# A change to a kernel

A Trainium2 kernel in raw Bass. Each change is traced through the code before it is run; then its result is given, and at the end why.

## The inputs

From the reference program:

~~~python
D_MODEL = 1024
BATCH = 1
SEQ = 256
DEPTH = 1
SSM_EXPAND = 1
D_INNER = SSM_EXPAND * D_MODEL
SSM_HEAD_DIM = 64
SSM_HEADS = D_INNER // SSM_HEAD_DIM
SSM_GROUPS = 4
D_STATE = 128
CONV_K = 4
CONV_DIM = D_INNER + 2 * SSM_GROUPS * D_STATE
SSD_CHUNK = 128
DT_MIN = 1e-3
DT_MAX = 1e-1
NSA_HEAD_DIM = 64
NSA_HEADS = D_MODEL // NSA_HEAD_DIM
NSA_GROUPS = 4
NSA_REP = NSA_HEADS // NSA_GROUPS
NSA_WIDTH = NSA_HEADS * NSA_HEAD_DIM
NSA_KV_WIDTH = NSA_GROUPS * NSA_HEAD_DIM
CMP_BLOCK = 32
CMP_STRIDE = 16
CMP_HIDDEN = 2 * NSA_HEAD_DIM
SEL_BLOCK = 64
SEL_TOPN = 8
WINDOW = 256
Q_BLOCK = 64
N_EXPERTS = 32
TOP_K = 4
D_EXPERT = D_MODEL
SWIGLU_ALPHA = 1.702
SWIGLU_LIMIT = 7.0
NORM_EPS = 1e-5
IN_WIDTHS = (
    D_INNER,
    CONV_DIM,
    SSM_HEADS,
    NSA_WIDTH,
    NSA_KV_WIDTH, NSA_KV_WIDTH,
    NSA_KV_WIDTH, NSA_KV_WIDTH,
    NSA_KV_WIDTH, NSA_KV_WIDTH,
    3 * NSA_HEADS,
    2 * D_MODEL,
)
IN_DIM = int(sum(IN_WIDTHS))
~~~

The reference program's inputs, by name, type and shape:

~~~text
x: float32 [1, 256, 1024]
mix_norm_w: float32 [1, 1024]
w_in: float32 [1, 1024, 7744]
conv_w: float32 [1, 4, 2048]
conv_b: float32 [1, 2048]
dt_bias: float32 [1, 16]
a_log: float32 [1, 16]
d_skip: float32 [1, 16]
ssm_norm_w: float32 [1, 1024]
cmp_pos_k: float32 [1, 32, 64]
cmp_w1_k: float32 [1, 2048, 128]
cmp_w2_k: float32 [1, 128, 64]
cmp_pos_v: float32 [1, 32, 64]
cmp_w1_v: float32 [1, 2048, 128]
cmp_w2_v: float32 [1, 128, 64]
w_branch_ssm: float32 [1, 1024, 1024]
w_branch_nsa: float32 [1, 1024, 1024]
w_out: float32 [1, 1024, 1024]
ffn_norm_w: float32 [1, 1024]
router_w: float32 [1, 1024, 32]
router_b: float32 [1, 32]
w_gate_up: float32 [1, 32, 1024, 2048]
b_gate_up: float32 [1, 32, 2048]
w_down: float32 [1, 32, 1024, 1024]
b_down: float32 [1, 32, 1024]
final_norm_w: float32 [1024]
~~~

## The kernel

This version passes the check below. Parts that the changes do not touch are left out, as marked.

~~~python
from contextlib import ExitStack
import concourse.bass as bass
from concourse import mybir
F32 = mybir.dt.float32
I32 = mybir.dt.int32
U32 = mybir.dt.uint32
F32R = mybir.dt.float32r
BF16 = mybir.dt.bfloat16
ALU = mybir.AluOpType
ACT = mybir.ActivationFunctionType
AX = mybir.AxisListType
P = 128
D = 1024
SEQ = 256
T = SEQ // P
KT = D // P
HEADS = 16
GROUPS = 4
REP = HEADS // GROUPS
DH = 64
CMP_BLOCK, CMP_STRIDE = 32, 16
NCMP = (SEQ - CMP_BLOCK) // CMP_STRIDE + 1
EXPERTS = 32
TOPK = 4
EPS = 1e-5
NEG = -1e30
CAP = 64
RING = 12
STREAM = 4
SPLITS = 3
SLOT = 2048
BIG = 2 * SLOT
SLOTS = 8
GU_U, DN_U = 4, 2
PAIR = 2 * (GU_U + DN_U)
PERIOD = 2 * PAIR
ONCE = SLOTS
FIRST_SLOT = (0, 1, 2, ONCE)
LOOP_SLOT = tuple((n + 3) % SLOTS for n in range(PERIOD))
OFF_Z, OFF_XBC, OFF_DT, OFF_Q = 0, 1024, 3072, 3088
OFF_KC, OFF_VC, OFF_KS, OFF_VS, OFF_KW, OFF_VW = 4112, 4368, 4624, 4880, 5136, 5392
OFF_NG, OFF_MG = 5648, 5696
UNITS = ([("xbc", m) for m in range(8)] + [("small", 0), ("kc", 0), ("vc", 0), ("ks", 0), ("kw", 0),
# ... lines 44 to 46 left out
NU = len(UNITS)
SPLIT_UNITS = [u for u, (kind, _) in enumerate(UNITS) if kind not in ("w1k", "w1v")]
POOL_UNITS = [u for n, u in enumerate(SPLIT_UNITS) if UNITS[u][0] in ("mg", "bs")]
def token_order():
    u = {x: n for n, x in enumerate(UNITS)}
    out = []
    def unit(kind, m=0):
        out.extend([("H", u[(kind, m)]), ("P", u[(kind, m)])])
    for m in range(8):
# ... lines 56 to 121 left out
    first, last = out.index(("GR", 0)), out.index(("PT", 15))
# ... lines 123 to 132 left out
TOKENS = token_order()
def hybrid_block(nc, x, mix_norm_w, w_in, conv_w, conv_b, dt_bias, a_log, d_skip, ssm_norm_w,
# ... lines 135 to 137 left out
    with ExitStack() as ctx:
        def sb(name, shape, dt=F32):
            return ctx.enter_context(nc.sbuf_tensor(name, shape, dt))
        def sem(name):
            return ctx.enter_context(nc.semaphore(name))
        def part(t, off, *dims):
            n = 1
            for d in dims:
                n *= d
            names = "abcde"[:len(dims)]
            rank = len(t.shape) - 1
            flat = t[:] if rank == 1 else t[:].rearrange(
                "p " + " ".join("wxyz"[:rank]) + " -> p (" + " ".join("wxyz"[:rank]) + ")")
            v = flat[:, off:off + n]
            if len(dims) == 1:
                return v
            return v.rearrange("p (" + " ".join(names) + ") -> p " + " ".join(names),
                               **{c: d for c, d in zip(names[1:], dims[1:])})
        def at_place(name, shape, place, dt=F32R):
            return nc.alloc_sbuf_tensor_at(name, shape, dt, offset=place)
        ring_at = -(-nc.sbuf_base // 32) * 32
        ring = sb("ring", [P, RING, SLOT])
        X = sb("X", [P, T, D])
        ht_at = -(-nc.sbuf_base // 32) * 32
        HT = sb("HT", [P, KT, SEQ])
        xc_at = -(-nc.sbuf_base // 32) * 32
        XC = sb("XC", [P, 16, SEQ])
        yv_at = -(-nc.sbuf_base // 32) * 32
        YV = sb("YV", [P, 8, SEQ])
        zs_at = -(-nc.sbuf_base // 32) * 32
        ZS = sb("ZS", [P, 8, SEQ])
        xdt_at = -(-nc.sbuf_base // 32) * 32
        XDT = sb("XDT", [P, 3 * D])
        ST = sb("ST", [P, D])
        E = sb("E", [P, 2, 512])
        ec_at = -(-nc.sbuf_base // 32) * 32
        EC = sb("EC", [P, 2, 512])
        CTE = sb("CTE", [P, 2, 512])
        TH = sb("TH", [P, 2, 512])
        VT = sb("VT", [P, 2, T, 256])
        GM = sb("GM", [P, 2, P])
        qt_at = -(-nc.sbuf_base // 32) * 32
        QT = sb("QT", [P, 8, SEQ])
        kd_at = -(-nc.sbuf_base // 32) * 32
        KD = sb("KD", [P, 2, GROUPS, SEQ])
        pr_at = -(-nc.sbuf_base // 32) * 32
        PR = sb("PR", [P, P])
        PC = sb("PC", [P, P])
        PH = sb("PH", [P, 96])
        IDN = sb("IDN", [P, P])
        UPP = sb("UPP", [P, P])
        UST = sb("UST", [P, P])
        ONE = sb("ONE", [P, P])
        ONE16 = sb("ONE16", [P, P], BF16)
        CM = sb("CM", [P, 256])
        CMC = sb("CMC", [P, T, 16])
        IOI = sb("IOI", [P, P], I32)
        IOT = sb("IOT", [P, P])
        EIO = sb("EIO", [P, EXPERTS])
        TH3 = sb("TH3", [P, 3])
        HM = sb("HM", [P, 8])
        W2K = sb("W2K", [P, 2, DH])
        W2V = sb("W2V", [P, DH])
        DTB = sb("DTB", [P, HEADS])
        ALG = sb("ALG", [P, HEADS])
        DCOL = sb("DCOL", [P, 8])
        RB = sb("RB", [P, EXPERTS])
        SM = sb("SM", [P, T, 64])
        DT = sb("DT", [P, 8, T, HEADS])
        ADT = sb("ADT", [P, T, HEADS])
        CS = sb("CS", [P, T, HEADS])
        DE = sb("DE", [P, HEADS])
        NG = sb("NG", [P, T, 48])
        ss = sb("ss", [P, 8])
        HID = sb("HID", [P, 2, GROUPS, 16])
        BDK = sb("BDK", [P, GROUPS, 2, 16])
        AMX = sb("AMX", [P, 3, 4, 4])
        OHE = sb("OHE", [P, 2, CAP], BF16)
        slot_at = [ring_at + 4 * SLOT * i for i in range(RING)]
        HTL = at_place("HTL", [P, KT, SEQ], slot_at[STREAM])
        OTL = at_place("OTL", [P, KT, SEQ], slot_at[STREAM + 1])
        WH = [at_place(f"WH{i}", [P, SLOT], slot_at[STREAM + 2 + 2 * i]) for i in range(SPLITS)]
        WL = [at_place(f"WL{i}", [P, SLOT], slot_at[STREAM + 3 + 2 * i]) for i in range(SPLITS)]
        MTL = at_place("MTL", [P, KT, SEQ], qt_at)
        HTH = at_place("HTH", [P, KT, SEQ], ht_at)
        OTH = at_place("OTH", [P, KT, SEQ], zs_at)
        YSH = at_place("YSH", [P, KT, SEQ], ec_at)
        YSL = at_place("YSL", [P, KT, SEQ], yv_at)
        HTHF, HTLF, OTHF, YSHF = [t[:].bitcast(F32) for t in (HTH, HTL, OTH, YSH)]
        WHF = [t[:].bitcast(F32) for t in WH]
        places = [at_place("slot0", [P, BIG], xdt_at + 4 * D, F32)[:],
                  at_place("slot1", [P, BIG], ec_at, F32)[:]]
        places += [part(ring, i * SLOT, BIG) for i in (4, 2, 8, 0, 10, 6)]
        places += [at_place("once", [P, BIG], xc_at + 4 * 2048, F32)[:]]
        VBD = part(ST, 0, 2, 8, DH)
        PCS = part(E, 0, T, HEADS, 16)
        PCT = part(E, 512, T, 2, P)
        CSR = part(EC, 512, 512)
        BTK = part(ZS, 0, GROUPS, P)
        HIDT = part(ST, 0, 5, P)
        KCP = EC[:].rearrange("p h (m j) -> p h m j", j=8)
        VCP = CTE[:].rearrange("p h (m j) -> p h m j", j=8)
        CST = part(GM, 0, 6, T, HEADS)
        RW_ = part(GM, 0, KT, EXPERTS)
        HVR = part(CTE, 0, 2, 2, REP, 16)
        KC2 = part(ZS, 0, GROUPS, SEQ)
        VC2 = part(ZS, 1024, GROUPS, SEQ)
        HN = part(ZS, 0, T, D)
        OT = part(ZS, 0, 8, SEQ)
        GA = part(XC, 0, T, 2048)
        SQ = EC
        SP = [part(XDT, 0, 2, 2, 256), part(XDT, 1024, 2, 2, 256), part(TH, 0, 2, 2, 256)]
        PTS = part(XDT, 2048, 2, 512)
        MG = GA[:, :, 0:D]
        H2 = part(XC, 0, T, D)
        H2T = part(XC, 2048, KT, SEQ)
        WFF = part(YV, 0, D)
        WFN = part(KD, 1024, D)
        BGF = [part(KD, 1024, D), part(YV, 1024, D)]
        BG3 = at_place("BG3", [P, 2048], kd_at, BF16)[:]
        UST16 = at_place("UST16", [P, P], pr_at + 4 * 64, BF16)[:]
        IDB = part(PR, 0, EXPERTS)
        WFC = part(PR, 32, KT)
        XTS = part(ZS, 0, KT, 2, CAP)
        SGA = part(ZS, 1024, 512)
        GBU = part(ZS, 1536, 512)
        LBU = part(HT, 0, 512)
        ABU = part(HT, 512, 512)
        ATS = part(HT, 1024, 4, P)
        YSB = part(HT, 1536, 512)
        CTS = part(QT, 0, 2, T, P)
        SPR = part(QT, 512, T, 2, CAP)
        CPR = part(QT, 768, T, 2, P)
        C2 = part(QT, 1408, 2, T, 2)
        SLT = part(QT, 1424, T, EXPERTS)
        CWP = part(QT, 1488, T, 2, CAP)
        CW = CWP[:, :, 0, 0:EXPERTS]
        MSK = at_place("MSK", [P, T, EXPERTS], qt_at + 4 * 1744, BF16)[:]
        MFAR = part(XDT, 768, T, EXPERTS)
        junk = part(XDT, 832, 4)
        LG = part(QT, 1808, T, EXPERTS)
# ... lines 279 to 281 left out
        RT = part(XDT, 512, 16, T, 8)
        SQX = part(XC, 2048, T, D)
        SQJ = part(XDT, 0, T, 256)
        RJ = part(ring, 0, T, D)
        IX8 = sb("IX8", [P, T, 8], U32)
        RCI = sb("RCI", [P, 1], I32)
        psum = ctx.enter_context(nc.psum_tensor("psum", [P, 8, 512], F32))
        ring_full = [sem(f"ring_full{i}") for i in range(STREAM)]
        slot_full = [sem(f"slot_full{i}") for i in range(SLOTS + 1)]
        unit_done = sem("unit_done")
        x_in = [sem(f"x_in{t}") for t in range(T)]
        wl_pool = sem("wl_pool")
# ... lines 294 to 333 left out
        def slot_view(u, *dims):
            return part(ring, (u % STREAM) * SLOT, *dims)
        def bank(b, *dims, off=0):
            n = 1
            for d in dims:
                n *= d
            v = psum[:, b, off:off + n]
            if len(dims) == 1:
                return v
            names = "abcde"[:len(dims)]
            return v.rearrange("p (" + " ".join(names) + ") -> p " + " ".join(names),
                               **{c: d for c, d in zip(names[1:], dims[1:])})
        NORM_BANKS = (3, 5, 6, 7)
        at_unit = {x: n for n, x in enumerate(UNITS)}
        def taken(eng, kind, m=0):
            u = at_unit[(kind, m)]
            eng.wait_ge(proj_free[bank_of[u]], freed[u] + 1)
        def low_ready(eng, i):
            u = SPLIT_UNITS[i]
            done = [w for w in SPLIT_UNITS[:i + 1] if (w in POOL_UNITS) == (u in POOL_UNITS)]
            eng.wait_ge(wl_pool if u in POOL_UNITS else wl_ready, len(done))
        class Own:
            def __init__(self, eng, s):
                self.eng, self.s, self.n = eng, s, 0
            def mark(self, ins):
                self.n += 1
                ins.then_inc(self.s, 1)
            def settle(self):
                self.eng.wait_ge(self.s, self.n)
        EX4 = EXPERTS // 4
        def units_to(pair, n):
            return pair * PAIR + (NU + GU_U + n)
        def loop_loads(i, pos):
            slot = LOOP_SLOT[pos]
            before = LOOP_SLOT[:pos].count(slot) + FIRST_SLOT.count(slot)
            return i * (16 * LOOP_SLOT.count(slot)) + 16 * (before + 1)
        def rounds(eng):
            eng.wait_ge(round_ready, 1)
            return eng.value_load(RCI[0:1, 0:1], min_val=EX4 - 1, max_val=4 * EX4 - 1)
        block = ctx.enter_context(nc.Block())
        @block.sync
        def _(sp):
            for t in range(T):
                sp.dma_start(X[:, t], x[0, P * t:P * t + P]).then_inc(x_in[t], 16)
            def w_cols(w, c0, n):
                return w[0, :, c0:c0 + n].rearrange("(k p) n -> p k n", p=P)
            first = {"z": OFF_Z, "xbc": OFF_XBC, "q": OFF_Q, "kc": OFF_KC, "vc": OFF_VC, "ks": OFF_KS,
                     "vs": OFF_VS, "kw": OFF_KW, "vw": OFF_VW, "mg": OFF_MG}
            for u, (kind, m) in enumerate(UNITS):
                if u == STREAM:
# ... lines 384 to 386 left out
                    for hh in range(2):
                        sp.dma_start(DCOL[64 * hh:64 * hh + 64, :], dcol[hh].partition_broadcast(64),
                                     allow_slow_non_contiguous=True).then_inc(small_in, 16)
                    sp.dma_start(W2K[:, 0], cmp_w2_k[0]).then_inc(small_in, 16)
                    sp.dma_start(W2K[:, 1], cmp_w2_k[0]).then_inc(small_in, 16)
                    sp.dma_start(W2V[:], cmp_w2_v[0]).then_inc(small_in, 16)
                    sp.dma_start(RB[:], router_b[0].partition_broadcast(P)).then_inc(small_in, 16)
                if u >= STREAM:
                    if u - STREAM in SPLIT_UNITS:
                        low_ready(sp, SPLIT_UNITS.index(u - STREAM))
                    else:
                        sp.wait_ge(unit_done, u - STREAM + 1)
                full = ring_full[u % STREAM]
                if kind == "small":
                    v = slot_view(u, KT, 64)
                    sp.dma_start(v[:, :, 0:16], w_cols(w_in, OFF_DT, 16)).then_inc(full, 16)
                    sp.dma_start(v[:, :, 16:64], w_cols(w_in, OFF_NG, 48)).then_inc(full, 16)
                elif kind in ("w1k", "w1v"):
                    w1 = cmp_w1_k if kind == "w1k" else cmp_w1_v
                    sp.dma_start(slot_view(u, 16, P), w1[0].rearrange("(k p) n -> p k n", p=P)).then_inc(full, 16)
                else:
                    w = {"bs": w_branch_ssm, "bn": w_branch_nsa, "wo": w_out}.get(kind, w_in)
                    sp.dma_start(slot_view(u, KT, 256), w_cols(w, first.get(kind, 0) + 256 * m, 256)
                                 ).then_inc(full, 16)
            def load_gu(e, j, slot):
                src = w_gate_up[0, e, 256 * j:256 * j + 256, :].rearrange("(p k) n -> p (k n)", k=2)
                sp.dma_start(places[slot], src).then_inc(slot_full[slot], 16)
            def load_dn(e, j, slot):
                src = w_down[0, e, 512 * j:512 * j + 512, :].rearrange("(p k) n -> p (k n)", k=4)
                sp.dma_start(places[slot], src).then_inc(slot_full[slot], 16)
            def load_at(pos, e, nxt, slot):
                h, n = pos // PAIR, pos % PAIR
                if n < 4:
                    load_gu(e + (2 * h + 1), n, slot)
                elif n < 6:
                    load_dn(e + 2 * h, n - 4, slot)
                elif n < 10:
                    load_gu(nxt if h else e + 2, n - 6, slot)
                else:
                    load_dn(e + (2 * h + 1), n - 10, slot)
            def first_load(n):
                if n < GU_U:
                    load_gu(0, n, FIRST_SLOT[n])
                else:
                    load_at(n - GU_U, 0, 4, LOOP_SLOT[n - GU_U])
            sp.wait_ge(pv_read, 16)
            first_load(0)
            sp.wait_ge(unit_done, at_unit[("bs", 3)] + 1)
            first_load(1)
            sp.wait_ge(unit_done, at_unit[("bn", 3)] + 1)
            first_load(2)
            low_ready(sp, len(SPLIT_UNITS) - 3)
            low_ready(sp, len(SPLIT_UNITS) - 2)
            first_load(4)
            sp.wait_ge(unit_done, at_unit[("wo", 1)] + 1)
            first_load(5)
            low_ready(sp, len(SPLIT_UNITS) - 4)
            low_ready(sp, len(SPLIT_UNITS) - 1)
            first_load(6)
            sp.wait_ge(unit_done, at_unit[("wo", 2)] + 1)
            first_load(7)
            sp.wait_ge(unit_done, NU)
            first_load(8)
            sp.wait_ge(bias_ready, 1)
            sp.wait_ge(rt_full, 1)
            sp.wait_ge(h2_ready, 4)
            first_load(3)
            for n in range(9, GU_U + PERIOD):
                before = max(q for q in range(n) if (FIRST_SLOT + LOOP_SLOT)[q] == (FIRST_SLOT + LOOP_SLOT)[n])
                sp.wait_ge(unit_done, NU + before + 1)
                first_load(n)
            last = rounds(sp)
            with sp.Fori(1, last) as i:
                for pos in range(PERIOD):
                    sp.wait_ge(unit_done, units_to(i * 2, pos - SLOTS + 1))
                    load_at(pos, (i % EX4) * 4, ((i + 1) % EX4) * 4, LOOP_SLOT[pos])
            for n, pos in enumerate((*range(PAIR + 6), PERIOD - 2, PERIOD - 1)):
                sp.wait_ge(unit_done, units_to(last * 2, n - SLOTS + 1))
                load_at(pos, EXPERTS - 4, 0, LOOP_SLOT[n])
            for t in range(T):
                sp.wait_ge(norm_ready, t + 1)
                sp.dma_start(out[0, P * t:P * t + P], RJ[:, t]).then_inc(stored, 16)
            sp.wait_ge(stored, 16 * T)
        @block.gpsimd
        def _(pool):
# ... lines 472 to 582 left out
            for m in range(4):
                cols = slice(256 * m, 256 * m + 256)
                pool.wait_ge(x2_ready, m + 1 if m < 3 else 5)
                g.tensor_tensor(H2[:, :, cols], X[:, :, cols], WFF[:, cols].unsqueeze(1).to_broadcast([P, T, 256]),
                                ALU.mult).then_inc(h2_ready, 1)
            pool.wait_ge(unit_done, NU)
            pool.wait_ge(h2_ready, 4)
            for r in (32, 96):
# ... lines 591 to 596 left out
        def _(pe):
            mm = nc.tensor.matmul
            def tr(o, i):
                return nc.tensor.transpose(o, i, IDN[:, :])
            pe.wait_ge(const_done, 1)
            pe.wait_ge(rows_in, 16 * 6)
            tr(bank(4, P), PR[:]).then_inc(par_full, 1)
            for b in range(4):
                for kk in range(2):
# ... lines 606 to 611 left out
            def half_unit(u, half):
# ... lines 613 to 646 left out
                if half == 1:
                    ins.then_inc(unit_done, 1)
                elif u == at_unit[("wo", 3)]:
                    ins.then_inc(wo_half, 1)
            def router(m, t):
                for kk in range(2):
                    ins = mm(bank(5 + t, EXPERTS), H2T[:, 2 * m + kk, P * t:P * t + P], RW_[:, 2 * m + kk],
                             start=(m == 0 and kk == 0), stop=(m == 3 and kk == 1))
                return ins
            for kind, k in TOKENS:
# ... lines 657 to 660 left out
                elif kind == "S1":
# ... lines 662 to 664 left out
                    mm(bank(4, 16, off=16), UPP[:], ADT[:, 1], start=True, stop=True)
                    mm(bank(4, 16, off=32), ONE[:], ADT[:, 0], start=True, stop=True).then_inc(s1_full, 1)
                elif kind == "XT":
                    c, half = k // 2, k % 2
# ... lines 669 to 680 left out
                elif kind == "HID":
# ... lines 682 to 684 left out
                    for j in range(16):
                        for kv, src in ((0, KCP), (1, VCP)):
# ... lines 687 to 689 left out
                            if j == 15:
                                ins.then_inc(unit_done, 1)
                elif kind == "HT":
                    pe.wait_ge(hid_act, 1)
                    tr(bank(7, P, off=P), HIDT[:, 4]).then_inc(hid_full, 1)
                elif kind == "K2":
                    pe.wait_ge(hid_ready, 1)
                    mm(bank(7, 64, off=256), W2K[:].rearrange("p a b -> p (a b)"),
                       HID[:, 0].rearrange("p a b -> p (a b)"), start=True, stop=True).then_inc(k2_full, 1)
                elif kind == "V2":
                    pe.wait_ge(hvr_ready, 1)
# ... lines 701 to 705 left out
                elif kind == "A":
# ... lines 707 to 717 left out
                    mm(bank(4, P), XC[:, 8 + gr, P * c:P * c + P], XC[:, 12 + gr, P * c:P * c + P],
                       start=True, stop=True).then_inc(a_full, 1)
                elif kind == "ST":
                    pe.wait_ge(xde_ready, k + 1)
# ... lines 722 to 753 left out
                elif kind == "GN":
# ... lines 755 to 760 left out
                    mm(o, ONE[:], SQ[:, k % 2, 0:SEQ], start=True, stop=False)
                    mm(o, ONE[:], SQ[:, k % 2, SEQ:2 * SEQ], start=False, stop=True).then_inc(gn_full, 1)
                elif kind == "CS":
                    pe.wait_ge(csr_ready, 1)
# ... lines 765 to 875 left out
            def every_other_pair(v, c):
                return v.rearrange("p (b i h two) -> p b h i two", b=2, h=2, two=2)[:, c // 2, c % 2]
            def bias(s):
                for c in range(4):
                    mm(psum[64 * (c % 2):64 * (c % 2) + 64, c // 2, :], OHE[0:96, s],
                       every_other_pair(BG3[0:96], c), start=True, stop=False)
# ... lines 882 to 885 left out
            mm(bank(3, EXPERTS, off=32), ONE16[:], MSK[:, 0], start=True, stop=False)
            mm(bank(3, EXPERTS, off=32), UST16, MSK[:, 1], start=False, stop=True).then_inc(rk_full, 1)
            mm(bank(4, EXPERTS), ONE16[:], MSK[:, 0], start=True, stop=False)
            mm(bank(4, EXPERTS), ONE16[:], MSK[:, 1], start=False, stop=True).then_inc(rk_full, 1)
            def gather(n):
                pe.wait_ge(spr_ready, n)
                for k in range(KT):
                    for t in range(T):
                        first = 256 * (k // 2) + k % 2
                        ins = mm(bank(5 + k // 4, P, off=P * (k % 4)), H2[:, t, first:first + 255:2],
                                 SPR[:, t].rearrange("p a b -> p (a b)"), start=(t == 0), stop=(t == T - 1))
                    if k % 4 == 3:
                        ins.then_inc(xte_full, 1)
            def gate_up(s, j, slot, loads_n):
                pe.wait_ge(slot_full[slot], loads_n)
                w = places[slot]
                for k in (2 * j, 2 * j + 1):
                    for c in range(4):
                        ins = mm(psum[64 * (c % 2):64 * (c % 2) + 64, c // 2, :], XTS[:, k, s],
                                 every_other_pair(w[:, 2048 * (k % 2):2048 * (k % 2) + 2048], c),
                                 start=False, stop=(k == KT - 1))
                ins.then_inc(unit_done, 1)
            def down(j, slot, loads_n):
                pe.wait_ge(slot_full[slot], loads_n)
                w = places[slot]
                for hf in range(2):
                    for k in range(2):
                        lhs = ATS[:, 2 * j + k, 64 * hf:64 * hf + 64]
                        for h in range(2):
                            at = 2048 * k + 1024 * hf + 512 * h
                            ins = mm(psum[64 * h:64 * h + 64, 2, :], lhs, w[:, at:at + 512],
                                     start=(j + hf + k == 0), stop=(j == 1 and hf + k == 2))
                ins.then_inc(unit_done, 1)
            def act_turned(n):
                pe.wait_ge(act_ready, n)
                for jb in range(4):
                    first = 256 * (jb // 2) + jb % 2
                    ins = tr(bank(7, 4, P)[:, jb], ABU[:, first:first + 255:2])
                ins.then_inc(at_full, 1)
            def weights_turned():
                for s in range(2):
                    for t in range(T):
                        ins = tr(bank(7, 2, T, P)[:, s, t], CPR[:, t, s])
                ins.then_inc(ct_full, 1)
            def combine(n, s):
                pe.wait_ge(y_ready, n + 1)
                pe.wait_ge(o_read, n * 2 + 1)
                for t in range(T):
                    for h in range(2):
                        r = slice(64 * h, 64 * h + 64)
                        ins = mm(psum[:, 3 + 2 * t + h, :], CTS[r, s, t], YSB[r, :], start=True, stop=True)
                    ins.then_inc(o_full, 1)
            pe.wait_ge(h2_ready, 4)
            gather(1)
            for j in range(GU_U):
                pe.wait_ge(xte_ready, 1 if j < 2 else 2)
                gate_up(0, j, FIRST_SLOT[j], 16)
                if j == 1:
                    pe.wait_ge(cw_ready, 1)
                    for t in range(T):
                        ins = tr(bank(4, T, P)[:, t], CWP[:, t].rearrange("p a b -> p (a b)"))
                    ins.then_inc(cwt_full, 1)
            last = rounds(pe)
            def odd_half(pair, i, pos, final):
                def at(n):
                    return LOOP_SLOT[pos + n], loop_loads(i, pos + n)
                pe.wait_ge(gu_read, pair * 2 + 1)
                bias(1)
                gate_up(1, 0, *at(0))
                combine(pair * 2, 1)
                pe.wait_ge(prep_done, pair + 1)
                weights_turned()
                gate_up(1, 1, *at(1))
                gate_up(1, 2, *at(2))
                pe.wait_ge(ct_ready, pair + 1)
                act_turned(pair * 2 + 1)
                gate_up(1, 3, *at(3))
                if not final:
                    pe.wait_ge(o_read, pair * 4 + 3)
                    gather(pair + 2)
                pe.wait_ge(at_ready, pair * 2 + 1)
                for j in range(DN_U):
                    down(j, *at(4 + j))
            def even_half(pair, i, pos):
                def at(n):
                    return LOOP_SLOT[pos + n], loop_loads(i, pos + n)
                pe.wait_ge(gu_read, pair * 2 + 2)
                pe.wait_ge(prep_done, pair + 2)
                bias(0)
                pe.wait_ge(xte_ready, pair * 2 + 4)
                gate_up(0, 0, *at(6))
                combine(pair * 2 + 1, 0)
                gate_up(0, 1, *at(7))
                gate_up(0, 2, *at(8))
                act_turned(pair * 2 + 2)
                gate_up(0, 3, *at(9))
                pe.wait_ge(at_ready, pair * 2 + 2)
                for j in range(DN_U):
                    down(j, *at(10 + j))
            with pe.Fori(0, last) as i:
                odd_half(i * 2, i, 0, False)
                even_half(i * 2, i, 0)
                odd_half(i * 2 + 1, i, PAIR, False)
                even_half(i * 2 + 1, i, PAIR)
            odd_half(last * 2, last, 0, False)
            even_half(last * 2, last, 0)
            odd_half(last * 2 + 1, last, PAIR, True)
            combine(last * 4 + 3, 0)
            act_turned(last * 4 + 4)
            pe.wait_ge(at_ready, last * 4 + 4)
            for j in range(DN_U):
                down(j, LOOP_SLOT[PAIR + 6 + j], loop_loads(last, PAIR + 6 + j))
            combine(last * 4 + 4, 1)
        @block.scalar
        def _(act):
# ... lines 1001 to 1005 left out
            for w, nrow in rows:
                flat = w[0] if len(w.shape) == 2 else w[0].rearrange("a b -> (a b)")
                act.dma_start(PR[at:at + nrow, :], flat.rearrange("(a b) -> a b", b=P)).then_inc(rows_in, 16)
                at += nrow
            act.wait_ge(dve_own, 1)
# ... lines 1011 to 1015 left out
            def split(u):
                i = SPLIT_UNITS.index(u)
                act.wait_ge(ring_full[u % STREAM], full_at[u])
                if i >= SPLITS:
                    act.wait_ge(unit_done, SPLIT_UNITS[i - SPLITS] + 1)
                n = KT * (64 if UNITS[u][0] == "small" else 256)
                a(WH[i % SPLITS][:, 0:n], slot_view(u, n), ACT.Copy).then_inc(wh_ready, 1)
# ... lines 1023 to 1032 left out
            for kind, k in TOKENS:
                if kind == "W":
                    split(k)
                elif kind == "LD":
                    act.wait_ge(pv_read, 16)
                    act.wait_ge(unit_done, at_unit[("bs", 3)] + 1)
                    act.dma_start(RW_, router_w[0].rearrange("(k p) e -> p k e", p=P)).then_inc(late_in, 16)
                    act.dma_start(WFF, ffn_norm_w[0].partition_broadcast(P)).then_inc(late_in, 16)
                    act.dma_start(WFC, ffn_norm_w[0].rearrange("(k p) -> p k", p=P),
                                  allow_slow_non_contiguous=True).then_inc(late_in, 16)
                    for c in range(2):
                        for r in (0, 32, 64):
# ... lines 1045 to 1048 left out
                elif kind == "P":
# ... lines 1050 to 1066 left out
                    pv = bank(b, 2, SEQ)
                    act.wait_ge(unit_done, k + 1)
                    if what == "xbc":
                        for f in range(2):
# ... lines 1071 to 1183 left out
                elif kind == "MT":
                    act.wait_ge(mt_full, k + 1)
                    a(HTH[:, 2 * k:2 * k + 2].rearrange("p a b -> p (a b)"), psum[:, 3 + k % 2], ACT.Copy,
                      scale=0.5).then_inc(mt_ready, 1)
            act.wait_ge(unit_done, NU)
            for h in range(2):
                act.dma_start(YSB[64 * h:64 * h + EXPERTS], b_down[0][:, 512 * h:512 * h + 512]
# ... lines 1191 to 1201 left out
            def tokens_in(fulls):
                for b in range(2):
                    act.wait_ge(xte_full, fulls + (b - 1))
                    a(XTS[:, 4 * b:4 * b + 4].rearrange("p a b c -> p (a b c)"), psum[:, 5 + b], ACT.Copy
                      ).then_inc(xte_ready, 1)
            def sigmoid(n):
                act.wait_ge(g_ready, n)
                a(SGA, GBU, ACT.Sigmoid, scale=1.702).then_inc(sig_ready, 1)
            def act_in(n):
                act.wait_ge(at_full, n)
                a(ATS.rearrange("p a b -> p (a b)"), psum[:, 7], ACT.Copy).then_inc(at_ready, 1)
            def down_out(units):
                act.wait_ge(unit_done, units)
                a(YSB, psum[:, 2], ACT.Copy).then_inc(y_ready, 1)
            def weights_in(n):
                act.wait_ge(ct_full, n)
                a(CTS.rearrange("p a b c -> p (a b c)"), psum[:, 7], ACT.Copy).then_inc(ct_ready, 1)
# ... lines 1219 to 1227 left out
            def pair_out(pair):
                weights_in(pair + 1)
                act_in(pair * 2 + 1)
                sigmoid(pair * 2 + 2)
                tokens_in(pair * 2 + 4)
                down_out(units_to(pair, 6))
                act_in(pair * 2 + 2)
                sigmoid(pair * 2 + 3)
                down_out(units_to(pair, 12))
# ... lines 1237 to 1253 left out
        def _(dve):
# ... lines 1255 to 1265 left out
            for t in range(T):
                v.tensor_scalar(HN[:, t], X[:, t], ss[:, 4 + t:5 + t], None, ALU.mult).then_inc(hn_ready, 1)
            dve.wait_ge(par_full, 1)
            own.mark(v.tensor_copy(PC[:], bank(4, P)))
# ... lines 1270 to 1274 left out
            def split(u):
                i = SPLIT_UNITS.index(u)
                dve.wait_ge(wh_ready, i + 1)
                n = KT * (64 if UNITS[u][0] == "small" else 256)
                v.tensor_tensor(WL[i % SPLITS][:, 0:n], slot_view(u, n), WHF[i % SPLITS][:, 0:n], ALU.subtract
                                ).then_inc(wl_ready, 1)
# ... lines 1281 to 1283 left out
            dve.sem_inc(wh_ready, 1)
            v.tensor_tensor(WL[0][:], slot_view(0, SLOT), WHF[0], ALU.subtract).then_inc(wl_ready, 1)
            for b in range(4):
                dve.wait_ge(ht_act, b + 1)
# ... lines 1288 to 1295 left out
            for kind, k in TOKENS:
# ... lines 1297 to 1313 left out
                elif kind == "P":
# ... lines 1315 to 1318 left out
                    pv = bank(b, 2, SEQ)
                    dve.wait_ge(unit_done, k + 1)
                    if what == "xbc":
                        dve.wait_ge(hv_done, m + 1)
# ... lines 1323 to 1374 left out
                elif kind == "DT":
# ... lines 1376 to 1381 left out
                    own.settle()
                    v.tensor_tensor(DT[:, 1], DT[:, 0], DT[:, 5], ALU.max).then_inc(dt_e, 1)
                    dve.wait_ge(dt_w, 1)
                    v.tensor_scalar(DT[:, 3], DT[:, 2], 1.0, None, ALU.add).then_inc(dt_e, 1)
                    dve.wait_ge(dt_e, 2)
                    own.mark(v.scalar_tensor_tensor(out=DT[:, 6], in0=DT[:, 3], scalar=-1.0, in1=DT[:, 2],
# ... lines 1388 to 1432 left out
                elif kind == "HID":
                    dve.wait_ge(unit_done, at_unit[("w1v", 0)] + 1)
                    h = HIDT
                    own.mark(v.tensor_copy(h[:, 0], bank(7, P)))
# ... lines 1437 to 1534 left out
                elif kind == "SC":
# ... lines 1536 to 1550 left out
                    own.settle()
                    v.tensor_scalar(AMX[:, b, 1], AMX[:, b, 0], -1.0, None, ALU.mult).then_inc(nm_ready, 1)
                elif kind == "RW":
                    t, j, b = k // 8, k % 8, k % 3
# ... lines 1555 to 1569 left out
            for t in range(T):
                if t == 0:
                    dve.wait_ge(wo_half, 1)
                else:
                    dve.wait_ge(unit_done, NU)
                xo = X[:, t, 768:D]
                v.tensor_tensor(xo, xo, bank(bank_of[NU - 1], T, 256)[:, t], ALU.add).then_inc(x2_ready, 1)
            for t in range(T):
                dve.wait_ge(h2t_full, 4 + t)
# ... lines 1579 to 1608 left out
            own.mark(v.tensor_scalar(MFAR, MSK, -1e4, 1e4, ALU.mult, ALU.add))
            v.tensor_scalar(RT[:, 1, :, 0:1], MX8[:, :, 0:1], -1.0, None, ALU.mult).then_inc(mx_ready, 1)
            own.settle()
            def gathers(*pairs):
                for t, s in pairs:
                    own.mark(v.tensor_scalar(SPR[:, t, s], IOT[:, 0:CAP], SLT[:, t, s:s + 1], ss[:, 4 + t:5 + t],
                                             ALU.is_equal, ALU.mult))
# ... lines 1616 to 1627 left out
            own.settle()
            v.tensor_scalar(RCI[:], RT[:, 8, 0, 0:1], float(EX4), float(EX4 - 1), ALU.mult, ALU.add).then_inc(round_ready, 1)
            dve.sem_inc(o_read, 1)
            dve.wait_ge(te_ready, 1)
# ... lines 1632 to 1647 left out
            dve.sem_inc(cw_ready, 1)
            def prepare(e0, base, first=False):
                cols = bass.ds(e0, 2)
                if first:
# ... lines 1652 to 1654 left out
                if not first:
                    v.tensor_copy(OHE[0:96], IDB[0:96, cols].unsqueeze(2).to_broadcast([96, 2, CAP])
                                  ).then_inc(dve_own, 1)
                dve.wait_ge(dve_own, base + (7 if first else 3))
                if not first:
                    for t in range(T):
# ... lines 1661 to 1664 left out
                    dve.sem_inc(spr_ready, 1)
                v.tensor_scalar(SLT[:, :, cols], SLT[:, :, cols], float(-CAP), None, ALU.add).then_inc(dve_own, 1)
                for t in range(T):
                    for s in range(2):
# ... lines 1669 to 1672 left out
            def gated(n, units, own_at):
                dve.wait_ge(unit_done, units)
                gu = psum[:, 0:2, :].rearrange("p q (f two) -> p q f two", two=2)
                v.tensor_scalar(GBU.rearrange("p (q f) -> p q f", q=2), gu[:, :, :, 0], 7.0, None, ALU.min
# ... lines 1677 to 1685 left out
            def summed(n):
                for t in range(T):
                    dve.wait_ge(o_full, n * 2 + (t + 1))
                    xo = X[:, t].rearrange("p (a b) -> p a b", a=2)
                    v.tensor_tensor(xo, xo, psum[:, 3 + 2 * t:5 + 2 * t, :], ALU.add).then_inc(o_read, 1)
            PREP = 12
# ... lines 1692 to 1696 left out
            def pair_summed(pair, nxt):
                summed(pair * 2)
                dve.wait_ge(ct_full, pair + 1)
                prepare(nxt, pair * per + base)
                gated(pair * 2 + 2, units_to(pair, 4), pair * per + (base + PREP + 1))
                summed(pair * 2 + 1)
                gated(pair * 2 + 3, units_to(pair, 10), pair * per + (base + PREP + 2))
# ... lines 1704 to 1724 left out
_INS = ['x', 'mix_norm_w', 'w_in', 'conv_w', 'conv_b', 'dt_bias', 'a_log', 'd_skip', 'ssm_norm_w',
# ... lines 1726 to 1728 left out
def kernel(**inputs):
# ... lines 1730 to 1735 left out
    for name in _INS:
        a = _np.ascontiguousarray(inputs[name])
        arrays[f"in_{name}_dram"] = a
        args.append(nc.dram_tensor(f"in_{name}_dram", a.shape, _mybir.dt.from_np(a.dtype), kind="ExternalInput").ap())
    args.append(nc.dram_tensor("out_0_dram", (1, 256, 1024), _mybir.dt.float32, kind="ExternalOutput").ap())
# ... lines 1741 to 1744 left out
~~~

## The check

Each version is built for the chip and then run in the instruction-level simulator with its race detector on. The run must end, and the outputs must be finite and agree with the reference within bounds. A version can fail by a data race, a semaphore race, a deadlock, NaN or inf, wrong values, a read of memory that it has not written, or a refusal by the build. The simulator fills memory that was never written with NaN and refuses most reads of bytes that still belong to an earlier tile.

## Change 1, to the kernel above

~~~diff
--- before.py
+++ after.py
@@ -29,14 +29,16 @@
 STREAM = 4
 SPLITS = 3
 SLOT = 2048
-BIG = 2 * SLOT
-SLOTS = 8
+BIG = 4 * SLOT
+HALF = BIG // 2
+SLOTS = 4
 GU_U, DN_U = 4, 2
 PAIR = 2 * (GU_U + DN_U)
 PERIOD = 2 * PAIR
-ONCE = SLOTS
-FIRST_SLOT = (0, 1, 2, ONCE)
-LOOP_SLOT = tuple((n + 3) % SLOTS for n in range(PERIOD))
+UNITS_4 = PERIOD // 2
+FIRST_SLOT = (0, 1)
+LOOP_SLOT = tuple((n + 2) % SLOTS for n in range(UNITS_4))
+PARTS = ("G0a", "G0b", "G1a", "G1b", "D0", "G2a", "G2b", "last")
 OFF_Z, OFF_XBC, OFF_DT, OFF_Q = 0, 1024, 3072, 3088
 OFF_KC, OFF_VC, OFF_KS, OFF_VS, OFF_KW, OFF_VW = 4112, 4368, 4624, 4880, 5136, 5392
 OFF_NG, OFF_MG = 5648, 5696
@@ -225,10 +227,9 @@
         YSL = at_place("YSL", [P, KT, SEQ], yv_at)
         HTHF, HTLF, OTHF, YSHF = [t[:].bitcast(F32) for t in (HTH, HTL, OTH, YSH)]
         WHF = [t[:].bitcast(F32) for t in WH]
-        places = [at_place("slot0", [P, BIG], xdt_at + 4 * D, F32)[:],
-                  at_place("slot1", [P, BIG], ec_at, F32)[:]]
-        places += [part(ring, i * SLOT, BIG) for i in (4, 2, 8, 0, 10, 6)]
-        places += [at_place("once", [P, BIG], xc_at + 4 * 2048, F32)[:]]
+        places = [at_place("slot0", [P, BIG], xdt_at + 4 * D, F32)[:]]
+        places += [part(ring, i * SLOT, BIG) for i in (4, 0, 8)]
+        once = at_place("once", [P, HALF], xc_at + 4 * 2048, F32)[:]
         VBD = part(ST, 0, 2, 8, DH)
         PCS = part(E, 0, T, HEADS, 16)
         PCT = part(E, 512, T, 2, P)
@@ -287,7 +288,8 @@
         RCI = sb("RCI", [P, 1], I32)
         psum = ctx.enter_context(nc.psum_tensor("psum", [P, 8, 512], F32))
         ring_full = [sem(f"ring_full{i}") for i in range(STREAM)]
-        slot_full = [sem(f"slot_full{i}") for i in range(SLOTS + 1)]
+        slot_full = [sem(f"slot_full{i}") for i in range(SLOTS)]
+        part_full = {n: sem(f"part_full_{n}") for n in PARTS}
         unit_done = sem("unit_done")
         x_in = [sem(f"x_in{t}") for t in range(T)]
         wl_pool = sem("wl_pool")
@@ -363,9 +365,9 @@
         EX4 = EXPERTS // 4
         def units_to(pair, n):
             return pair * PAIR + (NU + GU_U + n)
-        def loop_loads(i, pos):
-            slot = LOOP_SLOT[pos]
-            before = LOOP_SLOT[:pos].count(slot) + FIRST_SLOT.count(slot)
+        def loop_loads(i, unit):
+            slot = LOOP_SLOT[unit]
+            before = LOOP_SLOT[:unit].count(slot) + FIRST_SLOT.count(slot)
             return i * (16 * LOOP_SLOT.count(slot)) + 16 * (before + 1)
         def rounds(eng):
             eng.wait_ge(round_ready, 1)
@@ -408,61 +410,72 @@
                     w = {"bs": w_branch_ssm, "bn": w_branch_nsa, "wo": w_out}.get(kind, w_in)
                     sp.dma_start(slot_view(u, KT, 256), w_cols(w, first.get(kind, 0) + 256 * m, 256)
                                  ).then_inc(full, 16)
-            def load_gu(e, j, slot):
-                src = w_gate_up[0, e, 256 * j:256 * j + 256, :].rearrange("(p k) n -> p (k n)", k=2)
-                sp.dma_start(places[slot], src).then_inc(slot_full[slot], 16)
-            def load_dn(e, j, slot):
-                src = w_down[0, e, 512 * j:512 * j + 512, :].rearrange("(p k) n -> p (k n)", k=4)
-                sp.dma_start(places[slot], src).then_inc(slot_full[slot], 16)
-            def load_at(pos, e, nxt, slot):
-                h, n = pos // PAIR, pos % PAIR
-                if n < 4:
-                    load_gu(e + (2 * h + 1), n, slot)
-                elif n < 6:
-                    load_dn(e + 2 * h, n - 4, slot)
-                elif n < 10:
-                    load_gu(nxt if h else e + 2, n - 6, slot)
+            def gate_up_rows(e, ab):
+                return w_gate_up[0, e, 512 * ab:512 * ab + 512, :].rearrange("(p k) n -> p (k n)", k=4)
+            def down_rows(e):
+                return w_down[0, e].rearrange("(p k) n -> p (k n)", k=8)
+            def load_half(rows, hi, to, full):
+                sp.dma_start(to, rows[:, HALF * hi:HALF * hi + HALF]).then_inc(full, 16)
+            def half_place(slot, hi):
+                return places[slot][:, HALF * hi:HALF * hi + HALF]
+            def load_at(unit, e, nxt, slot):
+                h, n = unit // 6, unit % 6
+                if n < 2:
+                    rows = gate_up_rows(e + (2 * h + 1), n)
+                elif n == 2:
+                    rows = down_rows(e + 2 * h)
+                elif n < 5:
+                    rows = gate_up_rows(nxt if h else e + 2, n - 3)
                 else:
-                    load_dn(e + (2 * h + 1), n - 10, slot)
-            def first_load(n):
-                if n < GU_U:
-                    load_gu(0, n, FIRST_SLOT[n])
-                else:
-                    load_at(n - GU_U, 0, 4, LOOP_SLOT[n - GU_U])
+                    rows = down_rows(e + (2 * h + 1))
+                sp.dma_start(places[slot], rows).then_inc(slot_full[slot], 16)
             sp.wait_ge(pv_read, 16)
-            first_load(0)
+            load_half(gate_up_rows(0, 0), 0, half_place(0, 0), part_full["G0a"])
             sp.wait_ge(unit_done, at_unit[("bs", 3)] + 1)
-            first_load(1)
+            load_half(gate_up_rows(0, 0), 1, half_place(0, 1), slot_full[0])
             sp.wait_ge(unit_done, at_unit[("bn", 3)] + 1)
-            first_load(2)
+            load_half(gate_up_rows(0, 1), 0, half_place(1, 0), part_full["G0b"])
             low_ready(sp, len(SPLIT_UNITS) - 3)
             low_ready(sp, len(SPLIT_UNITS) - 2)
-            first_load(4)
+            load_half(gate_up_rows(1, 0), 1, half_place(2, 1), part_full["G1a"])
             sp.wait_ge(unit_done, at_unit[("wo", 1)] + 1)
-            first_load(5)
+            load_half(gate_up_rows(1, 1), 0, half_place(3, 0), part_full["G1b"])
             low_ready(sp, len(SPLIT_UNITS) - 4)
             low_ready(sp, len(SPLIT_UNITS) - 1)
-            first_load(6)
+            load_half(gate_up_rows(1, 0), 0, half_place(2, 0), slot_full[2])
             sp.wait_ge(unit_done, at_unit[("wo", 2)] + 1)
-            first_load(7)
-            sp.wait_ge(unit_done, NU)
-            first_load(8)
+            load_half(gate_up_rows(1, 1), 1, half_place(3, 1), slot_full[3])
             sp.wait_ge(bias_ready, 1)
             sp.wait_ge(rt_full, 1)
             sp.wait_ge(h2_ready, 4)
-            first_load(3)
-            for n in range(9, GU_U + PERIOD):
-                before = max(q for q in range(n) if (FIRST_SLOT + LOOP_SLOT)[q] == (FIRST_SLOT + LOOP_SLOT)[n])
-                sp.wait_ge(unit_done, NU + before + 1)
-                first_load(n)
+            load_half(gate_up_rows(0, 1), 1, once, slot_full[1])
+            sp.wait_ge(unit_done, NU)
+            load_half(gate_up_rows(2, 0), 1, half_place(1, 1), part_full["G2a"])
+            sp.wait_ge(unit_done, NU + 1)
+            load_half(down_rows(0), 0, half_place(0, 0), part_full["D0"])
+            sp.wait_ge(unit_done, NU + 2)
+            load_half(down_rows(0), 1, half_place(0, 1), slot_full[0])
+            sp.wait_ge(unit_done, NU + 3)
+            load_half(gate_up_rows(2, 0), 0, half_place(1, 0), slot_full[1])
+            sp.wait_ge(unit_done, NU + 5)
+            load_half(gate_up_rows(2, 1), 0, half_place(2, 0), part_full["G2b"])
+            sp.wait_ge(unit_done, NU + 6)
+            load_half(gate_up_rows(2, 1), 1, half_place(2, 1), slot_full[2])
+            for unit in range(5, UNITS_4):
+                sp.wait_ge(unit_done, units_to(0, 2 * unit - 6))
+                load_at(unit, 0, 4, LOOP_SLOT[unit])
             last = rounds(sp)
             with sp.Fori(1, last) as i:
-                for pos in range(PERIOD):
-                    sp.wait_ge(unit_done, units_to(i * 2, pos - SLOTS + 1))
-                    load_at(pos, (i % EX4) * 4, ((i + 1) % EX4) * 4, LOOP_SLOT[pos])
-            for n, pos in enumerate((*range(PAIR + 6), PERIOD - 2, PERIOD - 1)):
-                sp.wait_ge(unit_done, units_to(last * 2, n - SLOTS + 1))
-                load_at(pos, EXPERTS - 4, 0, LOOP_SLOT[n])
+                for unit in range(UNITS_4):
+                    sp.wait_ge(unit_done, units_to(i * 2, 2 * unit - 6))
+                    load_at(unit, (i % EX4) * 4, ((i + 1) % EX4) * 4, LOOP_SLOT[unit])
+            for unit in range(9):
+                sp.wait_ge(unit_done, units_to(last * 2, 2 * unit - 6))
+                load_at(unit, EXPERTS - 4, 0, LOOP_SLOT[unit])
+            for hi in range(2):
+                sp.wait_ge(unit_done, units_to(last * 2, 12 + hi - 1 + 0))
+                load_half(down_rows(EXPERTS - 1), hi, half_place(LOOP_SLOT[9], hi),
+                          slot_full[LOOP_SLOT[9]] if hi else part_full["last"])
             for t in range(T):
                 sp.wait_ge(norm_ready, t + 1)
                 sp.dma_start(out[0, P * t:P * t + P], RJ[:, t]).then_inc(stored, 16)
@@ -891,36 +904,41 @@
                 pe.wait_ge(spr_ready, n)
                 for k in range(KT):
                     for t in range(T):
-                        first = 256 * (k // 2) + k % 2
-                        ins = mm(bank(5 + k // 4, P, off=P * (k % 4)), H2[:, t, first:first + 255:2],
+                        first = 512 * (k // 4) + k % 4
+                        ins = mm(bank(5 + k // 4, P, off=P * (k % 4)), H2[:, t, first:first + 509:4],
                                  SPR[:, t].rearrange("p a b -> p (a b)"), start=(t == 0), stop=(t == T - 1))
                     if k % 4 == 3:
                         ins.then_inc(xte_full, 1)
-            def gate_up(s, j, slot, loads_n):
-                pe.wait_ge(slot_full[slot], loads_n)
-                w = places[slot]
+            def gate_up(s, j, slot, loads_n=None, early=None, w=None):
+                if early:
+                    pe.wait_ge(part_full[early], 16)
+                if loads_n is not None:
+                    pe.wait_ge(slot_full[slot], loads_n)
+                if w is None:
+                    w = places[slot][:, HALF * (j % 2):HALF * (j % 2) + HALF]
                 for k in (2 * j, 2 * j + 1):
                     for c in range(4):
                         ins = mm(psum[64 * (c % 2):64 * (c % 2) + 64, c // 2, :], XTS[:, k, s],
                                  every_other_pair(w[:, 2048 * (k % 2):2048 * (k % 2) + 2048], c),
                                  start=False, stop=(k == KT - 1))
                 ins.then_inc(unit_done, 1)
-            def down(j, slot, loads_n):
-                pe.wait_ge(slot_full[slot], loads_n)
+            def down(j, slot, loads_n=None, early=None):
+                if early:
+                    pe.wait_ge(part_full[early], 16)
+                if loads_n is not None:
+                    pe.wait_ge(slot_full[slot], loads_n)
                 w = places[slot]
-                for hf in range(2):
-                    for k in range(2):
-                        lhs = ATS[:, 2 * j + k, 64 * hf:64 * hf + 64]
-                        for h in range(2):
-                            at = 2048 * k + 1024 * hf + 512 * h
-                            ins = mm(psum[64 * h:64 * h + 64, 2, :], lhs, w[:, at:at + 512],
-                                     start=(j + hf + k == 0), stop=(j == 1 and hf + k == 2))
+                for k in range(4 * j, 4 * j + 4):
+                    lhs = ATS[:, k // 2, 64 * (k % 2):64 * (k % 2) + 64]
+                    for h in range(2):
+                        at = 1024 * k + 512 * h
+                        ins = mm(psum[64 * h:64 * h + 64, 2, :], lhs, w[:, at:at + 512],
+                                 start=(k == 0), stop=(k == 7))
                 ins.then_inc(unit_done, 1)
             def act_turned(n):
                 pe.wait_ge(act_ready, n)
                 for jb in range(4):
-                    first = 256 * (jb // 2) + jb % 2
-                    ins = tr(bank(7, 4, P)[:, jb], ABU[:, first:first + 255:2])
+                    ins = tr(bank(7, 4, P)[:, jb], ABU[:, jb:jb + 509:4])
                 ins.then_inc(at_full, 1)
             def weights_turned():
                 for s in range(2):
@@ -939,62 +957,67 @@
             gather(1)
             for j in range(GU_U):
                 pe.wait_ge(xte_ready, 1 if j < 2 else 2)
-                gate_up(0, j, FIRST_SLOT[j], 16)
+                if j == 0:
+                    gate_up(0, 0, 0, None, "G0a")
+                elif j == 1:
+                    gate_up(0, 1, 0, 16)
+                elif j == 2:
+                    gate_up(0, 2, 1, None, "G0b")
+                else:
+                    gate_up(0, 3, 1, 16, None, once)
                 if j == 1:
                     pe.wait_ge(cw_ready, 1)
                     for t in range(T):
                         ins = tr(bank(4, T, P)[:, t], CWP[:, t].rearrange("p a b -> p (a b)"))
                     ins.then_inc(cwt_full, 1)
             last = rounds(pe)
-            def odd_half(pair, i, pos, final):
-                def at(n):
-                    return LOOP_SLOT[pos + n], loop_loads(i, pos + n)
+            def odd_half(pair, i, unit, final, early=(None, None, None)):
+                a, b, d = unit, unit + 1, unit + 2
                 pe.wait_ge(gu_read, pair * 2 + 1)
                 bias(1)
-                gate_up(1, 0, *at(0))
+                gate_up(1, 0, LOOP_SLOT[a], loop_loads(i, a), early[0])
                 combine(pair * 2, 1)
                 pe.wait_ge(prep_done, pair + 1)
                 weights_turned()
-                gate_up(1, 1, *at(1))
-                gate_up(1, 2, *at(2))
+                gate_up(1, 1, LOOP_SLOT[a])
+                gate_up(1, 2, LOOP_SLOT[b], loop_loads(i, b), early[1])
                 pe.wait_ge(ct_ready, pair + 1)
                 act_turned(pair * 2 + 1)
-                gate_up(1, 3, *at(3))
+                gate_up(1, 3, LOOP_SLOT[b])
                 if not final:
                     pe.wait_ge(o_read, pair * 4 + 3)
                     gather(pair + 2)
                 pe.wait_ge(at_ready, pair * 2 + 1)
-                for j in range(DN_U):
-                    down(j, *at(4 + j))
-            def even_half(pair, i, pos):
-                def at(n):
-                    return LOOP_SLOT[pos + n], loop_loads(i, pos + n)
+                down(0, LOOP_SLOT[d], loop_loads(i, d), early[2])
+                down(1, LOOP_SLOT[d])
+            def even_half(pair, i, unit, early=(None, None)):
+                a, b, d = unit + 3, unit + 4, unit + 5
                 pe.wait_ge(gu_read, pair * 2 + 2)
                 pe.wait_ge(prep_done, pair + 2)
                 bias(0)
                 pe.wait_ge(xte_ready, pair * 2 + 4)
-                gate_up(0, 0, *at(6))
+                gate_up(0, 0, LOOP_SLOT[a], loop_loads(i, a), early[0])
                 combine(pair * 2 + 1, 0)
-                gate_up(0, 1, *at(7))
-                gate_up(0, 2, *at(8))
+                gate_up(0, 1, LOOP_SLOT[a])
+                gate_up(0, 2, LOOP_SLOT[b], loop_loads(i, b), early[1])
                 act_turned(pair * 2 + 2)
-                gate_up(0, 3, *at(9))
+                gate_up(0, 3, LOOP_SLOT[b])
                 pe.wait_ge(at_ready, pair * 2 + 2)
-                for j in range(DN_U):
-                    down(j, *at(10 + j))
+                down(0, LOOP_SLOT[d], loop_loads(i, d))
+                down(1, LOOP_SLOT[d])
             with pe.Fori(0, last) as i:
-                odd_half(i * 2, i, 0, False)
-                even_half(i * 2, i, 0)
-                odd_half(i * 2 + 1, i, PAIR, False)
-                even_half(i * 2 + 1, i, PAIR)
+                odd_half(i * 2, i, 0, False, ("G1a", "G1b", "D0"))
+                even_half(i * 2, i, 0, ("G2a", "G2b"))
+                odd_half(i * 2 + 1, i, 6, False)
+                even_half(i * 2 + 1, i, 6)
             odd_half(last * 2, last, 0, False)
             even_half(last * 2, last, 0)
-            odd_half(last * 2 + 1, last, PAIR, True)
+            odd_half(last * 2 + 1, last, 6, True)
             combine(last * 4 + 3, 0)
             act_turned(last * 4 + 4)
             pe.wait_ge(at_ready, last * 4 + 4)
-            for j in range(DN_U):
-                down(j, LOOP_SLOT[PAIR + 6 + j], loop_loads(last, PAIR + 6 + j))
+            down(0, LOOP_SLOT[9], None, "last")
+            down(1, LOOP_SLOT[9], loop_loads(last, 9))
             combine(last * 4 + 4, 1)
         @block.scalar
         def _(act):
~~~

### Trace

1. The diff in order.
 - Constants: `BIG` = 8192 floats, `HALF` = 4096, `SLOTS` = 4, `UNITS_4` = 12, `FIRST_SLOT` = (0, 1), `LOOP_SLOT` = 2,3,0,1 repeated three times.
 - `places`: four 32 KiB slots plus `once` (16 KiB).
 - Semaphores: `slot_full` has 4, and eight `part_full` are added.
 - `loop_loads` now counts by load unit.
 - sync: half loads in the prologue, then whole-unit loads, then a split tail.
 - tensor: new strides in `gather`, `act_turned` and `down`; `gate_up` and `down` gain `early`; the halves index units.

2. Places. `slot0` starts at `xdt_at + 4 * D` and spans 32768 bytes: 8 KiB of XDT, ST 4 KiB, E 4 KiB, then EC, CTE, TH and VT at 4 KiB each. It stops before GM, and its second half begins exactly at `ec_at`. RT, MFAR and junk lie in XDT floats 512 to 1023, below it. Slots 1, 2 and 3 are ring 4-7, 0-3 and 8-11. `once` keeps its 16 KiB at XC float 2048. No new bytes are claimed.

3. Does any prologue load reach its bytes earlier than before? Old loads 0, 1, 2, 4, 5, 6, 7 went to XDT/ST/E, EC.., ring 4-5, 2-3, 8-9, 0-1, 10-11, and the new half loads hit the same bytes behind the same waits. Ring 6-7 still waits for `NU`. The `once` load now precedes the `NU` wait, but it waits for `h2_ready` 4. That needs `x2_ready` 5, whose last increment follows dve's `unit_done` wait for `NU`. So the ordering is carried over.

4. Row order for gate-up. `gate_up_rows` puts row 512ab + 4p + k at column 2048k. `gather` takes first = 512*(k//4) + k%4 with step 4. For k = 7, first = 515 and the slice is 515:1024:4, 128 columns in range. gate_up(j) reads half j%2 with k = 2j, 2j+1: j = 3 covers k = 6, 7, second half of ab = 1. It matches.

5. Row order for down. From `every_other_pair`, ABU column x on partition half h holds hidden index 2x + h. `ABU[:, jb:jb + 509:4]` gives x = jb + 4m, so hidden = 8m + 2jb + h. `down_rows` holds row 8p + k at 1024k, and `ATS[:, k // 2, 64 * (k % 2)...]` is jb = k//2, h = k%2. Starts at k = 0 and stops at k = 7 on each output half. Values agree. The activation between the PSUM read and ABU is partly left out (`gated`), but it is not changed.

6. Reuse of bytes in the prologue. PE counts: initial gate_up gives NU+1..NU+4, G1 NU+5..8, D0 NU+9..10, G2 NU+11..14.
 - D0 low waits for NU+1, high for NU+2: the readers of slot 0's two halves.
 - G2a low waits for NU+3, the reader of ring 4-5.
 - G2b waits for NU+5 and NU+6, the readers of ring 0-1 and 2-3.
 Every destination is free when overwritten.

7. Steady state. Load unit u replaces unit u-4, which ends at units_to(0, 2u-6). For u = 5: units_to(0, 4) = NU+8, after G1b. In round i, u = 0 gives units_to(2i, -6), the end of the previous round's unit 8, also slot 2. In the tail, units 0 to 8 load, then expert 31's down goes to slot 3; its halves wait for 11 and 12, the two steps of unit 5. loop_loads(last, 9) = 48*last + 48, the third load of slot 3 that round. The count closes.

8. Semaphore counts: slot_full[0] gets G0 high (16), D0 high (32); loop_loads(0, 2) = 32. slot_full[2] gets G1 low (16), G2b high (32). slot_full[3] gets G1b high (16). slot_full[1] gets `once` (16), G2a low (32); loop_loads(0, 3) = 32. Totals agree, but is each increment consumed by a wait before the next DMA on that semaphore is issued?

9. slot_full[0]: D0 high waits for NU+2, and gate_up(0, 1) waits for 16 before its NU+2 increment. Ordered. slot_full[2]: gate_up(1, 0) waits before NU+5, and the next load needs NU+6. Ordered. slot_full[3]: gate_up(1, 2) waits before NU+7, and unit 5 needs NU+8. Ordered.

10. slot_full[1]. sync issues `load_half(gate_up_rows(0, 1), 1, once, slot_full[1])` and does not wait for it to land. It later does `sp.wait_ge(unit_done, NU + 3)` and issues `load_half(gate_up_rows(2, 0), 0, half_place(1, 0), slot_full[1])`. What PE work precedes NU+3? `gate_up(0, 2, 1, None, "G0b")` has `loads_n` None, so it waits only on part_full["G0b"]. The first wait for slot_full[1] >= 16 is in `gate_up(0, 3, 1, 16, None, once)`, which leads to NU+4.
 So at NU+3 nobody has waited for the `once` load, and G2a low can be put in flight on the same semaphore.

11. Could queue order rescue it? Both are sync DMAs. The Trainium skill, on DMA queues, states that completion is not FIFO per issuing engine, and that with two DMAs in flight on one semaphore a wait can be filled by the later DMA's engine increments. PE's wait for 16 before reading `once` can then be met partly by G2a low, with `once` still incomplete. The intervening waits (NU, NU+1, NU+2, NU+3) depend on G0a, slot_full[0] and G0b, none of them on `once`. The question stays open: the wait has two possible sources.

12. Remaining places. part_full semaphores each have one DMA; their waits inside Fori stay met at 16 in later rounds. No wait forms a cycle: each prologue load depends only on work whose own loads were issued earlier. `rounds` has minimum 7, so the unrolled round 0 and the loop agree.

13. Weighing. Layout, arithmetic, counts and reuse close. The one fault is slot_full[1]: two DMAs that nothing orders both increment it while gate_up(0, 3) waits for 16. A read of `once` before it lands is a consequence of that ambiguous wait, so the semaphore fault ranks first and exists by ordering alone, whatever the timing. Forecast: the race detector reports a semaphore race.

Verdict before the run: it fails with a semaphore race (chance of passing: 12 in 100).

### Result

The version failed with a semaphore race.

~~~text
SemaphoreRace: SP (I-194) increments semaphore 105:slot_full1 from 16 to 32 and is not ordered after PE (I-3610)'s wait for it >= 16, which can be met by SP (I-186) (incremented it to 16) and also by this update: on hardware the wait may pass after either.
~~~

## Trying a fix

Step 10 found this fault. SP's I-186 is the `once` load (`slot_full1` to 16), I-194 G2a low (16 to 32), and PE's I-3610 the wait in `gate_up(0, 3, ...)`. A repair can order I-194 after that wait; NU+4, its step's increment, does so.

~~~diff
--- before.py
+++ after.py
@@ -456,5 +456,5 @@
             sp.wait_ge(unit_done, NU + 2)
             load_half(down_rows(0), 1, half_place(0, 1), slot_full[0])
-            sp.wait_ge(unit_done, NU + 3)
+            sp.wait_ge(unit_done, NU + 4)
             load_half(gate_up_rows(2, 0), 0, half_place(1, 0), slot_full[1])
             sp.wait_ge(unit_done, NU + 5)
~~~

PE passes its wait for 16 before it increments `unit_done` to NU+4, so G2a low is now ordered after it, and all totals stay as they were. No deadlock should arise: the fourth `gate_up` needs only loads already issued, `once` included, and the next SP wait was for NU+5 anyway. The other slots were ordered already by steps 8 and 9. What remains is a fault that the message hid, perhaps in the tail or at left-out lines. Chance of passing: 87 in 100.

The patched version passed the check.

The run confirms that waiting for NU+4 orders G2a low after PE's wait for 16, and that the counts still close; the patched version was not run on a chip. The patch cures the fault. It gives up the overlap of G2a low with `gate_up(0, 3)`, though ring 4-5 is free at NU+3. A separate semaphore for `once`, with `FIRST_SLOT` adjusted, is another place to mend.

## Why change 1 failed

A later increment is safe for a wait for at least a count if it is ordered after that wait, or after the increments the wait counted. G2a low was ordered after neither. The message names the missing order after the wait, and the hazard agrees with the Trainium skill's DMA page. Before the change, `FIRST_SLOT` ended in `ONCE` = 8, so the `once` load was the only one on `slot_full[8]`.

A chip can be harmed: that page reports stale data on trn2 when two DMAs in flight share a semaphore. PE could then read `once` before it lands (not run).

The trace in hindsight. The trace's forecast was right. Steps 10 and 11 decided the case and hold: the first gives the missing order, the second the reason it matters. The doubt left open in step 11 is settled by the message. Steps 3 and 5 lean partly on left-out lines: the earlier `x2_ready` increments and the rest of `gated`. The layout, row order and buffer reuse of steps 2 to 7 stand in the patched version too, where the check accepted them; only G2a low now waits one unit longer than step 6 says.

To carry over. When a change merges load semaphores or splits loads into halves, check, for each pair of successive DMAs on one semaphore where a wait counts the first but not the second, that the second is ordered after the wait that counts the first, or after the first's own increments have arrived; a matching total count does not show this.
